# A change to a kernel

A Trainium2 kernel in raw Bass. Each change is traced through the code before it is run; then its result is given, and at the end why.

## The inputs

From the reference program:

~~~python
D_MODEL = 1024
BATCH = 1
SEQ = 256
DEPTH = 1
CHUNK = 64
MIX_WIDTH = D_MODEL
ATT_WIDTH = D_MODEL // 2
HD = 64
N_Q = ATT_WIDTH // HD
N_KV = 2
GROUP = N_Q // N_KV
ML_WIDTH = MIX_WIDTH - ATT_WIDTH
ML_H = 4
ML_D = ML_WIDTH // ML_H
CONV_W = 4
ROPE_THETA = 10000.0
ATT_Q_W = N_Q * HD
ATT_KV_W = N_KV * HD
IN_SIZES = (ATT_Q_W, ATT_KV_W, ATT_KV_W, ML_WIDTH, ML_WIDTH, ML_WIDTH, ML_WIDTH, ML_H, ML_H)
IN_WIDTH = ATT_Q_W + 2 * ATT_KV_W + 4 * ML_WIDTH + 2 * ML_H
N_MEM = 256
MEM_HEADS = 4
MEM_HD = D_MODEL // MEM_HEADS
N_EXPERTS = 32
TOP_K = 4
D_FF = D_MODEL
SWIGLU_LIMIT = 7.0
SWIGLU_ALPHA = 1.702
MOE_BLOCK = 256
DEEPNORM_ALPHA = (2.0 * DEPTH) ** 0.25
DEEPNORM_BETA = (8.0 * DEPTH) ** -0.25
LN_EPS = 1e-5
kernel_name = 'hybrid_swa_mlstm_moe_encoder_layer'
_drawn_inputs = setup_inputs
def setup_inputs(seed: int = 0) -> dict:
    key = jax.random.key(seed)
    ks = iter(jax.random.split(key, 32))
    nrm = lambda shape: jax.random.normal(next(ks), shape, jnp.float32)
    L = DEPTH
    beta = DEEPNORM_BETA
    col_scale = np.concatenate([
        np.ones(ATT_Q_W + ATT_KV_W), np.full(ATT_KV_W, beta),
        np.ones(2 * ML_WIDTH), np.full(ML_WIDTH, beta), np.ones(ML_WIDTH + 2 * ML_H)]).astype(np.float32)
    return {
        'x': nrm((BATCH, SEQ, D_MODEL)),
        'mem': nrm((BATCH, N_MEM, D_MODEL)),
        'w_in': nrm((L, D_MODEL, IN_WIDTH)) * (D_MODEL ** -0.5) * jnp.asarray(col_scale),
        'conv_w': nrm((L, CONV_W, 2 * ML_WIDTH)) * (CONV_W ** -0.5),
        'conv_b': 0.02 * nrm((L, 2 * ML_WIDTH)),
        'attn_sinks': 0.5 * nrm((L, N_Q)),
        'b_igate': 0.1 * nrm((L, ML_H)),
        'b_fgate': jnp.linspace(3.0, 6.0, ML_H)[None, :] + 0.1 * nrm((L, ML_H)),
        'mlstm_norm_w': 1.0 + 0.02 * nrm((L, ML_WIDTH)),
        'w_out': nrm((L, MIX_WIDTH, D_MODEL)) * (MIX_WIDTH ** -0.5) * beta,
        'ln1_g': 1.0 + 0.02 * nrm((L, D_MODEL)),
        'ln1_b': 0.02 * nrm((L, D_MODEL)),
        'w_cq': nrm((L, D_MODEL, D_MODEL)) * (D_MODEL ** -0.5),
        'w_ck': nrm((L, D_MODEL, D_MODEL)) * (D_MODEL ** -0.5),
        'w_cv': nrm((L, D_MODEL, D_MODEL)) * (D_MODEL ** -0.5) * beta,
        'w_co': nrm((L, D_MODEL, D_MODEL)) * (D_MODEL ** -0.5) * beta,
        'ln2_g': 1.0 + 0.02 * nrm((L, D_MODEL)),
        'ln2_b': 0.02 * nrm((L, D_MODEL)),
        'w_router': nrm((L, D_MODEL, N_EXPERTS)) * (D_MODEL ** -0.5),
        'b_router': 0.01 * nrm((L, N_EXPERTS)),
        'w_gu': nrm((L, N_EXPERTS, D_MODEL, 2 * D_FF)) * (D_MODEL ** -0.5) * beta,
        'b_gu': 0.02 * nrm((L, N_EXPERTS, 2 * D_FF)),
        'w_down': nrm((L, N_EXPERTS, D_FF, D_MODEL)) * (D_FF ** -0.5) * beta,
        'b_down': 0.02 * nrm((L, N_EXPERTS, D_MODEL)),
        'ln3_g': 1.0 + 0.02 * nrm((L, D_MODEL)),
        'ln3_b': 0.02 * nrm((L, D_MODEL)),
    }
def setup_inputs(seed=0):
    import zlib
    import numpy as np
    out = dict(_drawn_inputs(seed))
    spreads = {}
    factors = {'conv_b': 8.0,
     'attn_sinks': 56.068,
     'b_igate': 64.0,
     'mlstm_norm_w': 23.522,
     'b_router': 7.414,
     'b_gu': 8.0,
     'b_down': 6.277,
     'ln3_g': 8.03,
     'ln3_b': 7.986}
    for name, (base, spread) in spreads.items():
        noise = np.random.default_rng([zlib.crc32(name.encode()), seed]).standard_normal(out[name].shape)
        drawn = base * np.exp(spread * noise) if base else spread * noise
        out[name] = __import__('jax').numpy.asarray(drawn.astype(out[name].dtype))
    for name, factor in factors.items():
        out[name] = (out[name] * factor).astype(out[name].dtype)
    return out
~~~

## The kernel

This version passes the check below. Parts that the changes do not touch are left out, as marked.

~~~python
from contextlib import ExitStack
import concourse.bass as bass
from concourse import mybir
F32 = mybir.dt.float32
BF16 = mybir.dt.bfloat16
I32 = mybir.dt.int32
U32 = mybir.dt.uint32
ALU = mybir.AluOpType
ACT = mybir.ActivationFunctionType
AX_X = mybir.AxisListType.X
P = 128
D = 1024
SEQ = 256
TT = SEQ // P
KT = D // P
CHUNK = 64
NCHUNK = SEQ // CHUNK
HD = 64
# ... lines 19 to 27 left out
N_EXP = 32
TOP_K = 4
# ... lines 30 to 32 left out
DEEPNORM_ALPHA = 2.0 ** 0.25
# ... lines 34 to 41 left out
SLOTS = 32
GROUPS = P // SLOTS
Q = D // GROUPS
MAX_PASSES = N_EXP + (SEQ * TOP_K) // (SLOTS + 1) + 2
# ... lines 46 to 48 left out
SLOT = 4096
# ... lines 50 to 57 left out
UNIT_SLOT = [6, 4, 0, 8, 10, 2]
# ... lines 59 to 65 stand in the diff
def front_slot(piece):
    n = PIECES.index(piece)
    return n % FRONT_SLOTS, n // FRONT_SLOTS + (n % FRONT_SLOTS > 0)
def layer_program(nc, x, memT, x_kv, w_mq, w_in, conv_p, early, early_par, late, w_out, ln_p, ln2_cols, w_cq, w_ck, w_cv, w_co,
                  w_router, b_router, w_gu, b_gu, w_down, b_down, out):
    with ExitStack() as ctx:
        def sb(name, shape, dt=F32):
            return ctx.enter_context(nc.sbuf_tensor(name, shape, dt))
        def sem(name):
            return ctx.enter_context(nc.semaphore(name))
        ring = sb("ring", [P, RING * SLOT])
        res = sb("res", [P, TT, D])
# ... lines 78 to 86 stand in the diff
            return ring[:, i * SLOT:(i + 1) * SLOT]
# ... lines 88 to 97 left out
        tT = S11[:, 0:half].rearrange("p (k t) -> p k t", k=KT)
        lnp = S11[:, half:SLOT]
# ... lines 100 to 127 left out
        sinks, bgate, normw = (early_c[:, E_PAR:E_PAR + 8], early_c[:, E_PAR + 8:E_PAR + 16],
# ... lines 129 to 134 stand in the diff
        bdown3 = route_c[:, 0:4 * P].bitcast(BF16)
        iota = late_c[:, L_IOTA:L_IOTA + SLOTS]
        key_row = late_c[:, L_KEYROW:L_KEYROW + N_EXP]
        rank_at = late_c[:, L_RANK:L_RANK + N_EXP]
        thresholds = late_c[:, L_THR:L_THR + SEQ // SLOTS]
# ... lines 140 to 179 left out
        xg = wk[:, 0:256].rearrange("p (b g s) -> p b g s", b=2, g=GROUPS)
        xg_second = sm[:, 0:256].rearrange("p (b g s) -> p b g s", b=2, g=GROUPS)
# ... lines 182 to 189 left out
        sgm = wk[:, 1664:1664 + Q]
        actT = wk[:, 1920:1920 + 2 * P].rearrange("p (b g s) -> p b g s", b=2, g=GROUPS)
        bdown_parts = wk[:, 1152:1152 + D // 2].bitcast(BF16)
# ... lines 193 to 199 stand in the diff
        onehot = wk[:, 2176:2432].rearrange("p (j e) -> p j e", j=8)
# ... lines 201 to 203 left out
        own_count, keys, beaten, placed, pos_row, earlier, npass_row, npass_own = (wk[:, 512 + 32 * i:544 + 32 * i] for i in range(8))
# ... lines 205 to 213 left out
        first, last = wk[:, 2960:2961], wk[:, 2961:2962]
# ... lines 215 to 218 left out
        logits = wk[:, 3296:3360].rearrange("p (t e) -> p t e", t=TT)
        top8 = wk[:, 3104:3120].rearrange("p (t k) -> p t k", t=TT)
        idx8 = wk[:, 3120:3136].bitcast(U32).rearrange("p (t k) -> p t k", t=TT)
        eg = wk[:, 3144:3152].rearrange("p (t k) -> p t k", t=TT)
        rmax = wk[:, 3152:3154]
# ... lines 224 to 227 left out
        selm = wk[:, 3232:3296].rearrange("p (t e) -> p t e", t=TT)
# ... lines 229 to 244 left out
        asum = sm[:, 188:204].rearrange("p (t h) -> p t h", t=TT)
        asnk = sm[:, 204:220].rearrange("p (t h) -> p t h", t=TT)
        lst = sm[:, 220:244].rearrange("p (t c s) -> p t c s", t=TT, c=2)
        lag = sm[:, 244:248].rearrange("p (t s) -> p t s", t=TT)
# ... lines 249 to 259 stand in the diff
        sums_ready, third_ready, values_ready = sem("sums_ready"), sem("third_ready"), sem("values_ready")
# ... lines 261 to 267 left out
        router_landed, bdown_landed = sem("router_landed"), sem("bdown_landed")
        ln_landed = [sem(f"ln{i}_landed") for i in range(1, 4)]
# ... lines 270 to 281 left out
        var_ready, lnlog_ready, normed = sem("var_ready"), sem("lnlog_ready"), sem("normed")
# ... lines 283 to 285 left out
        rmax_ready, rexp_ready, sel_ready, rank_ready = sem("rmax_ready"), sem("rexp_ready"), sem("sel_ready"), sem("rank_ready")
        tables_ready = sem("tables_ready")
# ... lines 288 to 297 stand in the diff
        gcl_ready, sgm_ready, act_ready = sem("gcl_ready"), sem("sgm_ready"), sem("act_ready")
        scT_done, scT_ready, aT_done, aT_ready = sem("scT_done"), sem("scT_ready"), sem("aT_done"), sem("aT_ready")
        y_ready, scattered = sem("y_ready"), sem("scattered")
        xrows_ready, xgT_done = sem("xrows_ready"), sem("xgT_done")
# ... lines 302 to 305 left out
        weighted, spread_ready, scale_ready, shifted = sem("weighted"), sem("spread_ready"), sem("scale_ready"), sem("shifted")
        def columns(w, c0, n):
# ... lines 308 to 318 left out
        UNITS = ["akav", "mq", "mk", "aq", "ck0", "ck1", "cvA", "hmT", "pv",
# ... lines 320 to 323 left out
        taken = {u: pair_taken[i % 2] for i, u in enumerate(UNITS)}
        TAKEN_BEFORE = {u: sum(TAKES[w] for w in UNITS[i % 2:i:2]) for i, u in enumerate(UNITS)}
        def unit_banks(u):
            p_ = PAIR_COUNT[u][0]
            return psum[2 * p_], psum[2 * p_ + 1]
        def wait_unit(eng, u):
            eng.wait_ge(pair_ready[PAIR_COUNT[u][0]], PAIR_COUNT[u][1])
        def wait_piece_used(eng, piece):
# ... lines 332 to 343 left out
            else:
# ... lines 345 to 350 stand in the diff
            for i in range(HEAD):
                kk = slice(HEAD_K * i, HEAD_K * i + HEAD_K)
                sp.dma_start(head[:, kk, :], x_kv[:, kk, :]).then_inc(head_landed[i], 16)
            def load_piece(n, piece):
# ... lines 355 to 358 left out
                sp.dma_start(slot_view(s, width), columns(w, c0, width)).then_inc(slot_landed[s], 16)
# ... lines 360 to 373 left out
            def load_unit(e, u, i):
# ... lines 375 to 380 stand in the diff
                e, c = FILL_ORDER[n]
                s = chunk_slot(e, c)
                if n < RING:
# ... lines 384 to 391 left out
                    elif s == 10:
# ... lines 393 to 400 stand in the diff
                src = w_gu[bass.ds(e, 1), i].rearrange("o p n -> (o p) n") if i < 2 else w_down[bass.ds(e, 1)].rearrange("o p n -> (o p) n")
# ... lines 402 to 447 left out
            sp.dma_start(ln3p, ln_p[2:3].to_broadcast([P, 2 * D])).then_inc(ln_landed[2], 16)
            sp.wait_ge(last_ready, 1)
            sp.dma_start(out[P:2 * P, 0:512], res[:, 1, 0:512]).then_inc(stored, 16)
# ... lines 451 to 453 left out
            sp.dma_start(out[P:2 * P, 512:D], res[:, 1, 512:D]).then_inc(stored, 16)
            sp.wait_ge(final_ready, 2)
            sp.dma_start(out[0:P, 512:D], normal_rows[:, 512:D]).then_inc(stored, 16)
            sp.wait_ge(stored, 32 * TT)
        @block.gpsimd
        def _(pool):
            steps_done = [0]
            def link(ins):
                steps_done[0] += 1
                ins.then_inc(pool_step, 1)
                pool.wait_ge(pool_step, steps_done[0])
            nc.gpsimd.memset(ones, 1.0).then_inc(zero_done, 1)
# ... lines 466 to 471 stand in the diff
            pool.wait_ge(parts_ready, 1)
# ... lines 473 to 488 left out
            nc.gpsimd.memset(lnm, 0.0).then_inc(bdown_split, 1)
# ... lines 490 to 513 left out
            link(tt(values[1][0], values[1][1], stage4, add))
# ... lines 515 to 524 stand in the diff
        def _(pe):
            mm = nc.tensor.matmul
            def open_unit(u):
                i = UNITS.index(u)
                if i > 1:
                    wait_taken(pe, UNITS[i - 2])
                return unit_banks(u)
            def close_unit(u, ins):
                ins.then_inc(pair_ready[PAIR_COUNT[u][0]], 1)
# ... lines 534 to 562 left out
            for k in range(KT):
# ... lines 564 to 566 left out
                for t in range(TT):
                    ins = mm(b1[:, VG * t:VG * t + VG], xk[:, k, t * P:(t + 1) * P], w[:, k, P:KV_W], start=k == 0 and t == 0, stop=k == KT - 1,
                             skip_group_check=True)
# ... lines 570 to 747 left out
            pe.wait_ge(router_scaled, 1)
# ... lines 749 to 776 left out
            def transpose_half(t, i, bank):
                for k in range(4 * i, 4 * i + 4):
                    ins = nc.tensor.transpose(bank[:, (k % 4) * P:(k % 4) * P + P], res[:, t, k * P:(k + 1) * P], ident)
# ... lines 780 to 791 stand in the diff
# ... lines 792 to 804 left out
            close_unit("x2T0", transpose_half(0, 1, b[1]))
            pe.wait_ge(co_sums, 4)
            last_product(Y, by_k(attended[1][1]), co_t4)
# ... lines 808 to 827 stand in the diff
            mm(psum[4][:, 32:64], strict, selm[:, 1, :], start=False, stop=True).then_inc(rank_ready, 1)
            for t in range(TT):
                ins = mm(psum[7][:, 32:64], ones, selm[:, t, :], start=t == 0, stop=t == 1)
# ... lines 831 to 833 left out
            def strip(bank, g):
# ... lines 835 to 843 stand in the diff
                ins.then_inc(gath_done, 1)
            def transpose_gathered():
                for b in range(2):
                    ins = nc.tensor.transpose(psum[5][:, b * P:(b + 1) * P], xrows.rearrange("p (q b) -> p b q", b=2)[:, b, :], ident)
                ins.then_inc(xgT_done, 1)
            def scatter(end=False):
                for t in range(TT):
                    for d in range(2):
                        r = slice(64 * d, 64 * d + 64)
                        ins = mm(psum[2 * t + d][:], scatT[r, t * P:(t + 1) * P], ysb[r, :], start=False, stop=end,
                                 skip_group_check=True)
# ... lines 855 to 858 left out
            wait_taken(pe, "logit")
# ... lines 860 to 867 left out
            def gate_and_up(bank, rows, words, c):
                w = words.rearrange("p (j n) -> p j n", j=2)
                for kk in range(2):
                    for g in range(GROUPS):
                        ins = mm(hidden(bank, g), rows[:, kk, c, :], half_columns(w[:, kk, :], g), start=False, stop=2 * c + kk == KT - 1,
                                 skip_group_check=True)
# ... lines 874 to 1033 left out
            with pe.Fori(heavy_turn + 1, LOOPS - 1) as it:
                for u in range(UNROLL):
# ... lines 1036 to 1041 stand in the diff
                all_passes(LOOPS - 1, u, ending=u == UNROLL - 1)
            total = pe.snap(passes, min_val=1, max_val=MAX_PASSES)
            pe.wait_ge(y_ready, total + 1)
            pe.wait_ge(scT_ready, total + 1)
            scatter(end=True)
            shifts = ln3p[:, D:2 * D]
            pe.wait_ge(ln_landed[2], 16)
# ... lines 1049 to 1055 stand in the diff
        @block.scalar
        def _(act_e):
            steps_done = [0]
            af = nc.scalar.activation
            def link(ins):
                steps_done[0] += 1
                ins.then_inc(act_step, 1)
                act_e.wait_ge(act_step, steps_done[0])
            act_e.dma_start(convp[:], conv_p).then_inc(conv_landed, 16)
            act_e.wait_ge(head_landed[HEAD - 1], 16)
            act_e.dma_start(early_c[:, E_PAR:E_W], early_par.rearrange("(o n) -> o n", o=1).to_broadcast([P, E_W - E_PAR])).then_inc(par_landed, 16)
# ... lines 1067 to 1077 left out
            af(av[CHUNK:P, 2, :], vals[0:CHUNK, 1, :], ACT.Copy).then_inc(taken["akav"], 1)
            wait_taken(act_e, "akav")
            SWAP = [(32 * i, 32 * (i ^ 1)) for i in range(4)]
            for d, o in SWAP:
                af(akrot[d:d + 32, :], akT[o:o + 32, CHUNK:], ACT.Copy).then_inc(krot_ready, 1)
            act_e.wait_ge(slot_landed[front_slot("mq")[0]], 16)
            act_e.dma_start(late_c[:], late[:, 0:L_W]).then_inc(late_landed, 16)
            act_e.dma_start(strict, late[:, L_STRICT:L_STRICT + P]).then_inc(late_landed, 16)
            for i in range(3):
# ... lines 1087 to 1093 stand in the diff
            af(sigq[:, 4:8], mkT, ACT.Sigmoid).then_inc(sig_ready, 1)
            nc.scalar.preload_act_table_set(EXP_LN)
            def take_T(u, dst, which=(0, 1)):
                wait_unit(act_e, u)
                for i in which:
                    af(dst[:, 2 * i:2 * i + 2, :], unit_banks(u)[i][:].rearrange("p (m t) -> p m t", m=2), ACT.Copy).then_inc(taken[u], 1)
            take_T("aq", aqT)
            act_e.wait_ge(mask_ready, TT)
            for b, s in enumerate((0, 0, 1)):
                for h in range(ML_H):
                    row = psum[6][:, h * P:(h + 1) * P] if b == 1 else masked[:, s, h, :]
                    af(decay[:, b, h, :], row, ACT.Exp, bias=csrc[:, s, h:h + 1], scale=-1.0).then_inc(decay_ready, 1)
            act_e.wait_ge(fm_ready, 1)
            af(dmin, fm, ACT.Exp, scale=-1.0).then_inc(dmin_ready, 1)
            act_e.wait_ge(decay_ready, 12)
            wait_taken(act_e, "aq")
            for d, o in SWAP:
                af(qrot[d:d + 32], aqT[o:o + 32], ACT.Copy).then_inc(qrot_ready, 1)
# ... lines 1112 to 1115 left out
            def copy_values(t, bank):
                af(mv1[:, t, :, 0:P], bank[:].rearrange("p (h d) -> p h d", h=ML_H), ACT.Copy).then_inc(mo_copied, 1)
            act_e.wait_ge(mo_product, 1)
            af(sigo[:, 0, :], psum[2][:], ACT.Copy).then_inc(mo_copied, 1)
            for t in range(TT):
                act_e.wait_ge(sco_ready, t + 1)
                for i in range(2):
                    af(prob[:, t, 4 * i:4 * i + 4, :], psum[4 + 2 * t + i][:].rearrange("p (h k) -> p h k", h=4), ACT.Copy,
                       scale=float(HD) ** -0.5).then_inc(sco_read, 1)
# ... lines 1125 to 1154 left out
            def rstd(first, t):
                act_e.wait_ge(var_ready, first + t + 1)
                link(af(lnt[:, 8 + t:9 + t], lag[:, t, 1:2], ACT.Ln, bias=epsc))
                af(lrs[:, t:t + 1], lnt[:, 8 + t:9 + t], ACT.Exp, scale=-0.5).then_inc(lnlog_ready, 1)
            def take_transposed(u, t, halves):
                wait_unit(act_e, u)
                for i in halves:
                    af(tT[:, 4 * i:4 * i + 4, t * P:(t + 1) * P], unit_banks(u)[i][:].rearrange("p (k t) -> p k t", k=4), ACT.Copy).then_inc(taken[u], 1)
            act_e.wait_ge(wo_product, 4)
            act_e.dma_start(lnp, ln_p[0:1].to_broadcast([P, 2 * D])).then_inc(ln_landed[0], 16)
# ... lines 1165 to 1172 left out
            def copy_query(t, i, bank):
                af(queries[t][i], bank[:].rearrange("p (m t) -> p m t", m=4), ACT.Copy).then_inc(cq_copied, 1)
# ... lines 1175 to 1189 left out
            for h in range(MEM_H):
                act_e.wait_ge(cpT_ready, h + 1)
                af(cPT[:, :, h, :], psum[4 + h][:].rearrange("p (m t) -> p m t", m=2), ACT.Copy).then_inc(cpT_read, 1)
# ... lines 1193 to 1216 stand in the diff
            act_e.wait_ge(tables_ready, 1)
# ... lines 1218 to 1220 left out
            def sigmoid(j):
                act_e.wait_ge(gcl_ready, j + 1)
                af(sgm, gcl, ACT.Sigmoid, scale=SWIGLU_ALPHA).then_inc(sgm_ready, 1)
# ... lines 1224 to 1250 stand in the diff
                one_pass(j)
# ... lines 1252 to 1266 left out
            af(rstd_last, ident, ACT.Copy, scale=lrs[:, 0:1]).then_inc(spread_ready, 1)
            for i in range(2):
                act_e.wait_ge(shifted, i + 1)
                af(normal_rows[:, 512 * i:512 * i + 512], psum[6 + i][:], ACT.Copy).then_inc(final_ready, 1)
        @block.vector
        def _(dve):
            steps_done = [0]
            v = nc.vector
            def link(ins):
                steps_done[0] += 1
                ins.then_inc(dve_step, 1)
                dve.wait_ge(dve_step, steps_done[0])
            def bc(ap, shape):
                return ap.to_broadcast(shape)
# ... lines 1281 to 1379 left out
            for b in range(3):
# ... lines 1381 to 1390 stand in the diff
                    link(v.memset(prob[0:CHUNK, 0, :, 0:CHUNK], -BIG))
# ... lines 1392 to 1394 left out
                v.tensor_tensor(prob[:, t], prob[:, t], bc(amax[:, t].rearrange("p (h o) -> p h o", o=1), [P, N_Q, P]), ALU.subtract).then_inc(pmax_ready, 1)
# ... lines 1396 to 1402 left out
            for t in range(TT):
# ... lines 1404 to 1407 left out
                v.tensor_tensor(prob[:, t], prob[:, t], bc(asum[:, t].rearrange("p (h o) -> p h o", o=1), [P, N_Q, P]), ALU.mult).then_inc(prob_ready, 1)
            def add_values(t, bank):
                vals = mv1[:, t, :, 0:P]
                v.tensor_tensor(vals, vals, bank[:].rearrange("p (h d) -> p h d", h=ML_H), ALU.add).then_inc(mo_added, 1)
# ... lines 1412 to 1624 left out
            dve.wait_ge(co_added, 6)
# ... lines 1626 to 1633 stand in the diff
            dve.wait_ge(co_added, 8)
            link(half_statistics(1, 1))
            v.bn_aggr(lag[:, 1, :], lst[:, 1].rearrange("p c s -> p (c s)")).then_inc(var_ready, 1)
            dve.wait_ge(var_ready, TT + 2)
            dve.wait_ge(low_ready, 1)
# ... lines 1639 to 1671 stand in the diff
            count_row = psum[7][:, 32:64]
            link(v.tensor_tensor(steps, bc(count_row[:, 0:1], [P, SEQ // SLOTS]), thresholds, ALU.is_gt))
# ... lines 1674 to 1678 left out
            link(v.tensor_scalar(beaten, keys, key_own, None, ALU.is_gt))
# ... lines 1680 to 1690 stand in the diff
            halves = thresholds.rearrange("p (o i two) -> p o i two", o=1, two=2)
            v.tensor_tensor(steps_of[:, :, :, 0], bc(count_row.rearrange("p (e o) -> p e o", o=1), [P, N_EXP, SEQ // SLOTS // 2]),
                            bc(halves[:, :, :, 0], [P, N_EXP, SEQ // SLOTS // 2]), ALU.is_gt)
            link(v.tensor_tensor(steps_of[:, :, :, 1], bc(rounding.rearrange("p (e o) -> p e o", o=1), [P, N_EXP, SEQ // SLOTS // 2]),
# ... lines 1695 to 1715 left out
            v.tensor_scalar(nwt[:, 12:13], rel[:, 0:1], 0.0, None, ALU.mult).then_inc(y_ready, 1)
# ... lines 1717 to 1745 left out
            def passes_till(place, least):
# ... lines 1747 to 1753 stand in the diff
                    ins.then_inc(dve_step, 1)
                    dve.wait_ge(dve_step, j * STEPS + (loop_base + count[0]))
# ... lines 1756 to 1761 stand in the diff
                dve.wait_ge(sgm_ready, j + 1)
                chain(v.tensor_tensor(sgm, sgm, gcl, ALU.mult))
                v.scalar_tensor_tensor(out=act, in0=ucl, scalar=1.0, in1=sgm, op0=ALU.add, op1=ALU.mult).then_inc(act_ready, 1)
                dve.wait_ge(aT_done, j + 1)
                v.tensor_copy(actT, psum[4][:, 0:2 * P].rearrange("p (b g s) -> p b g s", b=2, g=GROUPS)).then_inc(aT_ready, 1)
                dve.wait_ge(scT_done, j + 1)
                dve.wait_ge(hot_ready, j + 2)
                mark_gates(chain)
# ... lines 1770 to 1788 stand in the diff
            tail = [0]
            def link(ins):
                tail[0] += 1
                ins.then_inc(tail_step, 1)
                dve.wait_ge(tail_step, tail[0])
            for t in range(TT):
# ... lines 1795 to 1798 left out
                v.bn_aggr(lag[:, t, :], lst[:, t].rearrange("p c s -> p (c s)")).then_inc(var_ready, 1)
            dve.wait_ge(ln_landed[2], 16)
# ... lines 1801 to 1807 left out
            newton(lrs, lag[:, :, 1], 2, nwt[:, 8:10]).then_inc(scale_ready, 1)
# ... lines 1809 to 1816 left out
def tables():
# ... lines 1818 to 1829 left out
    late = np.zeros((P, L_STRICT + P), f)
# ... lines 1831 to 1838 left out
    late[:, L_RANK:L_RANK + N_EXP] = np.array(RANK_AT, f)[None, :]
    late[:, L_THR:L_THR + SEQ // SLOTS] = np.arange(SEQ // SLOTS)[None, :] * SLOTS
    late[:, L_THR] = -1.0
    late[:, L_KEY] = np.tile(keys, GROUPS)
# ... lines 1843 to 1848 stand in the diff
    import numpy as np
    import concourse.bacc as bacc
    from concourse.bass_utils import run_bass_kernel_spmd
    early, late = tables()
# ... lines 1853 to 1860 left out
    arrays = {
        "x": lay(x[0]), "memT": lay(mem[0].T), "x_kv": x_kv, "w_mq": w_mq, "w_in": lay(w_in),
        "conv_p": lay(conv.reshape(CONV_W + 1, 8, P).transpose(2, 1, 0)),
        "early": early,
# ... lines 1865 to 1871 stand in the diff
    }
    arrays = {f"in_{k}": np.asarray(a) for k, a in arrays.items()}
# ... lines 1874 to 1879 left out
~~~

## The check

Each version is built for the chip and then run in the instruction-level simulator with its race detector on. The run must end, and the outputs must be finite and agree with the reference within bounds. A version can fail by a data race, a semaphore race, a deadlock, NaN or inf, wrong values, a read of memory that it has not written, or a refusal by the build. The simulator fills memory that was never written with NaN and refuses most reads of bytes that still belong to an earlier tile.

## Change 1, to the kernel above

~~~diff
--- before.py
+++ after.py
@@ -59,7 +59,7 @@
 FILL_ORDER = [(0, 2), (0, 0), (0, 1), (0, 4), (0, 5), (0, 3), (1, 1), (1, 2), (1, 0), (1, 4), (1, 5), (1, 3)]
 E_TRI, E_COS, E_SIN, E_NEG, E_POS, E_PAR = 0, 128, 384, 640, 768, 896
 E_W = E_PAR + 8 + 8 + ML_W
-L_ID, L_IOTA, L_KEYROW, L_RANK, L_THR, L_KEY, L_E, L_SEL, L_AID, L_W = 0, 128, 192, 224, 256, 264, 265, 266, 268, 396
+L_ID, L_IOTA, L_KEYROW, L_RANK, L_THR, L_KEY, L_E, L_SEL, L_AID, L_STACK, L_ALPHA, L_W = 0, 128, 192, 224, 256, 264, 265, 266, 268, 396, 428, 432
 L_STRICT = L_W
 ROWS = 3 * 8
 L_EVEN = L_STRICT + P
@@ -78,9 +78,10 @@
         late_c = sb("late_c", [P, L_W])
         route_c = sb("route_c", [P, 4 * P])
         brow = sb("brow", [P, N_EXP])
+        shift_rows = sb("shift_rows", [P, Q])
         convp = sb("convp", [P, 8, CONV_W + 1])
         bgu3 = sb("bgu3", [P, 2 * D_FF], BF16)
-        sm = sb("sm", [P, 400])
+        sm = sb("sm", [P, 318])
         wk = sb("wk", [P, 3424])
         psum = [ctx.enter_context(nc.psum_tensor(f"bank{i}", [P, 512], F32)) for i in range(8)]
         def slot_words(i):
@@ -129,6 +130,8 @@
                                early_c[:, E_PAR + 16:E_PAR + 16 + ML_W])
         ident = late_c[:, L_ID:L_ID + P]
         scaled_ident = late_c[:, L_AID:L_AID + P]
+        stack_ident = late_c[:, L_STACK:L_STACK + N_EXP]
+        alpha_of = late_c[:, L_ALPHA:L_ALPHA + GROUPS]
         first_sel = late_c[:, L_SEL:L_SEL + 1]
         ones, strict = route_c[:, 0:P], route_c[:, P:2 * P]
         router_w = route_c[:, 2 * P:4 * P].rearrange("p (k e) -> p k e", k=KT)
@@ -193,7 +196,7 @@
         bdown_raw, bdown_rest = S9[:, D:2 * D], S8[:, 0:D]
         bias_w = wk[:, 0:256].rearrange("p (k e) -> p k e", k=KT)
         router_sums, router_rows = wk[:, 256:320], wk[:, 320:384]
-        rstd_diag = wk[:, 1664:1664 + P]
+        router_strips = wk[:, 0:2 * P]
         others = wk[:, 448:512].rearrange("p (t e) -> p t e", t=TT)
         shift = wk[:, 384:448].rearrange("p (t e) -> p t e", t=TT)
         ysb = wk[:, 2176:2688]
@@ -249,11 +252,12 @@
         lrs = sm[:, 248:250]
         cmax = sm[:, 250:258]
         csum = sm[:, 258:266]
-        lnt = sm[:, 266:282]
-        nwt = sm[:, 282:298]
-        epsc = sm[:, 298:299]
-        ln2g, ln2b = sm[:, 300:300 + KT], sm[:, 308:308 + KT]
-        lnm = sm[:, 316:318]
+        lnt = sm[:, 266:276]
+        nwt = sm[:, 276:292]
+        epsc = sm[:, 292:293]
+        ln2g, ln2b = sm[:, 294:294 + KT], sm[:, 302:302 + KT]
+        shift_cols = sm[:, 310:318].rearrange("p (b g) -> p b g", b=2)
+        lnm = sm[:, 286:288]
         unit_landed = [sem(f"unit_landed{i}") for i in range(UNROLL * UNITS_PER_EXPERT)]
         slot_landed = {i: sem(f"slot_landed{i}") for i in (*range(FRONT_SLOTS), *range(FRONT_SLOTS, RING, 2))}
         cq_product, cq_sums, cq_copied, cq_added = sem("cq_product"), sem("cq_sums"), sem("cq_copied"), sem("cq_added")
@@ -288,10 +292,11 @@
         order_ready = sem("order_ready")
         co_product, co_sums, co_added = sem("co_product"), sem("co_sums"), sem("co_added")
         low_ready, low_taken = sem("low_ready"), sem("low_taken")
-        rstd_ready, x2_ready, router_scaled = sem("rstd_ready"), sem("x2_ready"), sem("router_scaled")
+        rstd_ready, router_scaled = sem("rstd_ready"), sem("router_scaled")
         osel_ready, bias_used = sem("osel_ready"), sem("bias_used")
         centred, scaled_rows, lnm_ready = sem("centred"), sem("scaled_rows"), sem("lnm_ready")
-        high_ready, high_taken = sem("high_ready"), sem("high_taken")
+        strips_done, strips_taken = sem("strips_done"), sem("strips_taken")
+        shift_zeroed, shift_landed = sem("shift_zeroed"), sem("shift_landed")
         bdown_split, bdown_moved = sem("bdown_split"), sem("bdown_moved")
         chunk_used = [sem(f"chunk_used{c}") for c in range(EXP_CHUNKS)]
         hot_ready, hotg_ready, gath_done, xg_ready = sem("hot_ready"), sem("hotg_ready"), sem("gath_done"), sem("xg_ready")
@@ -345,6 +350,7 @@
                 wait_unit(eng, piece)
         def wait_taken(eng, u):
             eng.wait_ge(taken[u], TAKEN_BEFORE[u] + TAKES[u])
+        logit_sums = psum[7][:, 2 * N_EXP:4 * N_EXP]
         block = ctx.enter_context(nc.Block())
         @block.sync
         def _(sp):
@@ -375,6 +381,9 @@
                 at = UNIT_SLOT[u * UNITS_PER_EXPERT + i] * SLOT
                 src = w_gu[bass.ds(e, 1), i].rearrange("o p n -> (o p) n") if i < 2 else w_down[bass.ds(e, 1)].rearrange("o p n -> (o p) n")
                 sp.dma_start(ring[:, at:at + 2 * SLOT], src).then_inc(unit_landed[u * UNITS_PER_EXPERT + i], 16)
+            sp.wait_ge(shift_zeroed, 1)
+            for i in range(GROUPS):
+                sp.dma_start(shift_rows[32 * i:32 * i + 1, :], ln_p[1:2, D + Q * i:D + Q * i + Q]).then_inc(shift_landed, 16)
             for n in range(UNROLL * EXP_CHUNKS):
                 if n == LATE_AT:
                     load_piece(PIECES.index(LATE_PIECE), LATE_PIECE)
@@ -393,8 +402,7 @@
                         sp.wait_ge(cpT_ready, MEM_H)
                     else:
                         wait_unit(sp, "logit")
-                        sp.wait_ge(x2_ready, 1)
-                        sp.wait_ge(high_ready, 1)
+                        sp.wait_ge(centred, 3)
                 load_piece_of_expert(e, c)
             def load_last_pieces(e, i, used):
                 at = UNIT_SLOT[UNITS_PER_EXPERT + i]
@@ -466,6 +474,7 @@
             nc.gpsimd.memset(av[0:CHUNK, 0, :], 0.0)
             nc.gpsimd.memset(akT[:, 0:CHUNK], 0.0)
             nc.gpsimd.memset(epsc, LN_EPS)
+            nc.gpsimd.memset(shift_rows[:], 0.0).then_inc(shift_zeroed, 1)
             nc.gpsimd.memset(mv1[:, :, :, P:P + 1], 1.0)
             nc.gpsimd.memset(bgu_raw, 0.0).then_inc(zero_done, 1)
             pool.wait_ge(bgu_landed, 48)
@@ -515,10 +524,6 @@
             link(tt(values[1][1], values[1][1], stage5, add))
             wait_taken(pool, "cvB2")
             tt(values[0][1], values[0][1], stage3, add).then_inc(values_ready, 1)
-            low_cols = res[:, 1, 0:512]
-            pool.wait_ge(ln_landed[1], 16)
-            pool.wait_ge(scaled_rows, 1)
-            nc.gpsimd.tensor_tensor(low_cols, low_cols, lnp[:, D:D + 512], ALU.add).then_inc(x2_ready, 1)
             pool.wait_ge(tables_ready, 1)
             nc.gpsimd.tensor_copy(bdown3, bdown_parts).then_inc(bdown_moved, 1)
         @block.tensor
@@ -780,12 +785,19 @@
                 return ins
             def router(t, i, bank):
                 for k in range(4 * i, 4 * i + 4):
-                    ins = mm(bank[:, t * N_EXP:(t + 1) * N_EXP], tT[:, k, t * P:(t + 1) * P], router_w[:, k, :], start=k == 0, stop=k == KT - 1)
+                    f = slice(N_EXP * (k % 4), N_EXP * (k % 4) + N_EXP)
+                    ins = mm(bank[f, 0:P], router_w[:, k, :], tT[:, k, t * P:(t + 1) * P], start=i == 0, stop=i == 1, skip_group_check=True)
                 return ins
+            def sum_strips(t):
+                pe.wait_ge(strips_taken, t + 1)
+                return mm(logit_sums[:, t * N_EXP:(t + 1) * N_EXP], router_strips[:, t * P:(t + 1) * P], stack_ident, start=True, stop=True)
             def open_sum(t, d):
                 mm(psum[2 * t + d][:], no_rows[:, 0:P], no_rows, start=True, stop=False, skip_group_check=True)
             def add_rows(t, d):
                 mm(psum[2 * t + d][:], scaled_ident, res[:, t, d * 512:(d + 1) * 512], start=False, stop=False, skip_group_check=True)
+                for i in range(2):
+                    mm(psum[2 * t + d][:, Q * i:Q * i + Q], alpha_of[:, 2 * d + i:2 * d + i + 1].to_broadcast([P, P]), shift_rows[:], start=False, stop=False,
+                       skip_group_check=True)
             last_product(X, by_k(attended[0][0]), co_quarter[0][0])
             wait_taken(pe, "oT1")
             last_product(Y, by_k(attended[0][1]), co_quarter[1][0])
@@ -808,20 +820,17 @@
             pe.wait_ge(co_added, 6)
             b = open_unit("x2T1")
             transpose_half(1, 0, b[0]).then_inc(low_ready, 1)
-            lg = open_unit("logit")[0]
-            router(0, 0, lg)
-            router(0, 1, lg)
+            lg = open_unit("logit")
+            router(0, 0, lg[0])
+            router(0, 1, lg[0]).then_inc(strips_done, 1)
             pe.wait_ge(co_added, 8)
             close_unit("x2T1", transpose_half(1, 1, b[1]))
             pe.wait_ge(low_taken, 1)
-            router(1, 0, lg)
+            router(1, 0, lg[1])
+            sum_strips(0)
             wait_taken(pe, "x2T1")
-            close_unit("logit", router(1, 1, lg))
-            mm(psum[5][:], ident, lnp[:, D + 512:2 * D], start=True, stop=False)
-            pe.wait_ge(spread_ready, 1)
-            pe.wait_ge(centred, 2)
-            mm(psum[5][:], rstd_diag, res[:, 1, 512:D], start=False, stop=True).then_inc(high_ready, 1)
-            pe.wait_ge(normed, TT + 1)
+            router(1, 1, lg[1]).then_inc(strips_done, 1)
+            close_unit("logit", sum_strips(1))
             pe.wait_ge(sel_ready, 1)
             mm(psum[4][:, 0:32], strict, selm[:, 0, :], start=True, stop=True)
             mm(psum[4][:, 32:64], ones, selm[:, 0, :], start=True, stop=False)
@@ -835,9 +844,8 @@
                 return psum[bank][SLOTS * g:SLOTS * g + SLOTS, :]
             def gather(first=False):
                 for t in range(TT):
-                    if first and t == 1:
-                        pe.wait_ge(x2_ready, 1)
-                        pe.wait_ge(high_taken, 1)
+                    if first:
+                        pe.wait_ge(scaled_rows, 2 * t + 1)
                     for g in range(GROUPS):
                         ins = mm(strip(6, g)[:, 0:Q], hot[:, t, :], res[:, t, Q * g:Q * g + Q],
                                  start=t == 0, stop=t == 1, skip_group_check=True)
@@ -1036,6 +1044,7 @@
                     all_passes(it, u)
             for u in range(UNROLL):
                 if u == UNROLL - 1:
+                    pe.wait_ge(shift_landed, 16 * GROUPS)
                     for t in range(TT):
                         for d in range(2):
                             add_rows(t, d)
@@ -1049,7 +1058,7 @@
             for i in range(2):
                 mm(psum[6 + i][:], ident, shifts[:, 512 * i:512 * i + 512], start=True, stop=False)
             keep_warm(5)
-            pe.wait_ge(spread_ready, 2)
+            pe.wait_ge(spread_ready, 1)
             for i in range(2):
                 pe.wait_ge(weighted, i + 1)
                 mm(psum[6 + i][:], rstd_last, res[:, 0, 512 * i:512 * i + 512], start=False, stop=True).then_inc(shifted, 1)
@@ -1087,7 +1096,7 @@
                 act_e.dma_start(bgu_raw[N_EXP * i:N_EXP * (i + 1), :], b_gu).then_inc(bgu_landed, 16)
             act_e.dma_start(router_w, w_router.rearrange("(k p) n -> p k n", p=P)).then_inc(router_landed, 16)
             act_e.dma_start(brow[:], b_router.rearrange("(o n) -> o n", o=1).to_broadcast([P, N_EXP])).then_inc(router_landed, 16)
-            act_e.dma_start(sm[:, 300:300 + 2 * KT], ln2_cols).then_inc(router_landed, 16)
+            act_e.dma_start(sm[:, 294:294 + 3 * KT], ln2_cols).then_inc(router_landed, 16)
             wait_taken(act_e, "mq")
             af(sigq[:, 0:4], mqT, ACT.Sigmoid).then_inc(sig_ready, 1)
             wait_taken(act_e, "mk")
@@ -1193,24 +1202,26 @@
             take_T("oT0", tT[:, 0:4])
             take_T("oT1", tT[:, 4:8])
             act_e.wait_ge(co_product, 4)
-            act_e.dma_start(lnp, ln_p[1:2].to_broadcast([P, 2 * D])).then_inc(ln_landed[1], 16)
+            act_e.dma_start(lnp[:, 0:D], ln_p[1:2, 0:D].to_broadcast([P, D])).then_inc(ln_landed[1], 16)
             rstd(TT, 0)
             take_transposed("x2T0", 0, (0, 1))
             act_e.wait_ge(low_ready, 1)
             af(tT[:, 0:4, P:2 * P], unit_banks("x2T1")[0][:].rearrange("p (k t) -> p k t", k=4), ACT.Copy).then_inc(low_taken, 1)
-            rstd(TT, 1)
+            act_e.wait_ge(strips_done, 1)
+            af(router_strips[:, 0:P], unit_banks("logit")[0][:, 0:P], ACT.Copy).then_inc(strips_taken, 1)
             wait_unit(act_e, "x2T1")
             af(tT[:, 4:8, P:2 * P], unit_banks("x2T1")[1][:].rearrange("p (k t) -> p k t", k=4), ACT.Copy).then_inc(taken["x2T1"], 1)
-            act_e.wait_ge(centred, 1)
+            rstd(TT, 1)
+            act_e.wait_ge(strips_done, 2)
+            af(router_strips[:, P:2 * P], unit_banks("logit")[1][:, 0:P], ACT.Copy).then_inc(strips_taken, 1)
+            act_e.wait_ge(centred, 2)
             act_e.wait_ge(rstd_ready, 2)
+            af(res[:, 0, :], res[:, 0, :], ACT.Copy, scale=lrs[:, 0:1]).then_inc(scaled_rows, 1)
             af(res[:, 1, 0:512], res[:, 1, 0:512], ACT.Copy, scale=lrs[:, 1:2]).then_inc(scaled_rows, 1)
-            af(rstd_diag, ident, ACT.Copy, scale=lrs[:, 1:2]).then_inc(spread_ready, 1)
-            act_e.wait_ge(high_ready, 1)
-            af(res[:, 1, 512:D], psum[5][:], ACT.Copy).then_inc(high_taken, 1)
+            act_e.wait_ge(centred, 3)
+            af(res[:, 1, 512:D], res[:, 1, 512:D], ACT.Copy, scale=lrs[:, 1:2]).then_inc(scaled_rows, 1)
             act_e.wait_ge(gath_done, 1)
             af(xrows, psum[6][:, 0:Q], ACT.Copy).then_inc(xrows_ready, 1)
-            act_e.wait_ge(xgT_done, 1)
-            af(wk[:, 0:2 * P], psum[5][:, 0:2 * P], ACT.Copy).then_inc(xg_ready, 1)
             act_e.wait_ge(rmax_ready, 1)
             for t in range(TT):
                 af(eg[:, t, :], top8[:, t, 0:TOP_K], ACT.Exp, bias=rmax[:, t:t + 1], accum_out=rsum[:, t:t + 1]).then_inc(rexp_ready, 1)
@@ -1224,27 +1235,25 @@
             def gates(j):
                 act_e.wait_ge(scT_done, j + 1)
                 af(scatT, psum[7][:, 0:SEQ], ACT.Copy).then_inc(scT_ready, 1)
-            def gathered(j, columns):
+            def gathered(j):
                 act_e.wait_ge(gath_done, j + 1)
                 af(xrows, psum[6][:, 0:Q], ACT.Copy).then_inc(xrows_ready, 1)
-                act_e.wait_ge(xgT_done, j + 1)
-                af(columns, psum[5][:, 0:2 * P], ACT.Copy).then_inc(xg_ready, 1)
             def rows_out(j):
                 act_e.wait_ge(chunk_used[5], j + 1)
                 af(ysb, psum[7][:], ACT.Copy).then_inc(y_ready, 1)
             def one_pass(j):
                 sigmoid(j)
                 gates(j)
-                gathered(j + 1, wk[:, 0:2 * P])
+                gathered(j + 1)
                 rows_out(j)
             def two_passes(j):
-                gathered(j + 1, sm[:, 0:2 * P])
+                gathered(j + 1)
                 gates(j)
                 sigmoid(j)
                 sigmoid(j + 1)
                 rows_out(j)
                 gates(j + 1)
-                gathered(j + 2, wk[:, 0:2 * P])
+                gathered(j + 2)
                 rows_out(j + 1)
             till_first = passes_till(0, 1)
             with act_e.Fori(0, till_first) as j:
@@ -1381,10 +1390,9 @@
                 v.scalar_tensor_tensor(out=decay[:, b], in0=psum[5 + b][:].rearrange("p (h t) -> p h t", h=ML_H), scalar=float(P) ** -0.5,
                                        in1=decay[:, b], op0=ALU.mult, op1=ALU.mult).then_inc(wts_ready, 1)
             def newton(y, var, n, tmp):
-                link(v.tensor_tensor(tmp, y, y, ALU.mult))
-                link(v.scalar_tensor_tensor(out=tmp, in0=var, scalar=epsc, in1=tmp, op0=ALU.add, op1=ALU.mult))
-                link(v.tensor_scalar(tmp, tmp, -0.5, 1.5, ALU.mult, ALU.add))
-                return v.tensor_tensor(y, y, tmp, ALU.mult)
+                link(v.scalar_tensor_tensor(out=tmp, in0=var, scalar=epsc, in1=y, op0=ALU.add, op1=ALU.mult))
+                link(v.scalar_tensor_tensor(out=tmp, in0=tmp, scalar=-0.5, in1=y, op0=ALU.mult, op1=ALU.mult))
+                return v.scalar_tensor_tensor(out=y, in0=tmp, scalar=1.5, in1=y, op0=ALU.add, op1=ALU.mult)
             def window_softmax(t):
                 dve.wait_ge(sco_read, 2 * t + 2)
                 if t == 0:
@@ -1626,8 +1634,8 @@
             half_statistics(1, 0)
             wait_unit(dve, "x2T0")
             dve.wait_ge(ln_landed[1], 16)
-            link(v.scalar_tensor_tensor(out=res[:, 0, :], in0=res[:, 0, :], scalar=lag[:, 0, 0:1], in1=lnp[:, 0:D], op0=ALU.subtract, op1=ALU.mult))
-            v.scalar_tensor_tensor(out=res[:, 0, :], in0=res[:, 0, :], scalar=lrs[:, 0:1], in1=lnp[:, D:2 * D], op0=ALU.mult, op1=ALU.add).then_inc(normed, 1)
+            v.scalar_tensor_tensor(out=res[:, 0, :], in0=res[:, 0, :], scalar=lag[:, 0, 0:1], in1=lnp[:, 0:D], op0=ALU.subtract,
+                                   op1=ALU.mult).then_inc(centred, 1)
             dve.wait_ge(co_product, 7)
             dve.wait_ge(co_added, 7)
             add_product(1, 1, Y).then_inc(co_added, 1)
@@ -1639,33 +1647,30 @@
             v.scalar_tensor_tensor(out=res[:, 1, 0:512], in0=res[:, 1, 0:512], scalar=lag[:, 1, 0:1], in1=lnp[:, 0:512], op0=ALU.subtract,
                                    op1=ALU.mult).then_inc(centred, 1)
             fold(1)
+            def add_shift(j, columns):
+                dve.wait_ge(xgT_done, j + 1)
+                v.tensor_tensor(columns, psum[5][:, 0:2 * P].rearrange("p (b g s) -> p b g s", b=2, g=GROUPS),
+                                bc(shift_cols.rearrange("p b (g o) -> p b g o", o=1), [P, 2, GROUPS, SLOTS]), ALU.add).then_inc(xg_ready, 1)
+            wait_unit(dve, "logit")
+            for t in range(TT):
+                v.scalar_tensor_tensor(out=logits[:, t, :], in0=logit_sums[:, t * N_EXP:(t + 1) * N_EXP], scalar=lrs[:, t:t + 1], in1=shift[:, t, :],
+                                       op0=ALU.mult, op1=ALU.add).then_inc(taken["logit"], 1)
+            wait_taken(dve, "logit")
+            for t in range(TT):
+                ins = v.max(top8[:, t, :], logits[:, t, :])
+            link(ins)
+            link(v.memset(top8[:, :, TOP_K:8], 3.0e38))
+            for t in range(TT):
+                ins = v.match_replace(others[:, t, :], top8[:, t, :], logits[:, t, :], -3.0e38)
+            link(ins)
+            v.tensor_tensor(selm, others, logits, ALU.not_equal).then_inc(sel_ready, 1)
             wait_unit(dve, "x2T1")
             v.scalar_tensor_tensor(out=res[:, 1, 512:D], in0=res[:, 1, 512:D], scalar=lag[:, 1, 0:1], in1=lnp[:, 512:D], op0=ALU.subtract,
                                    op1=ALU.mult).then_inc(centred, 1)
-            wait_unit(dve, "logit")
-            for t in range(TT):
-                v.scalar_tensor_tensor(out=logits[:, t, :], in0=unit_banks("logit")[0][:, t * N_EXP:(t + 1) * N_EXP], scalar=lrs[:, t:t + 1], in1=shift[:, t, :],
-                                       op0=ALU.mult, op1=ALU.add).then_inc(taken["logit"], 1)
-            wait_taken(dve, "logit")
-            for t in range(TT):
-                ins = v.max(top8[:, t, :], logits[:, t, :])
-            link(ins)
-            link(v.memset(top8[:, :, TOP_K:8], 3.0e38))
-            for t in range(TT):
-                ins = v.match_replace(others[:, t, :], top8[:, t, :], logits[:, t, :], -3.0e38)
-            link(ins)
-            v.tensor_tensor(selm, others, logits, ALU.not_equal).then_inc(sel_ready, 1)
-            for t in range(TT):
-                ins = v.max_index(idx8[:, t, :], top8[:, t, :], logits[:, t, :])
-            link(ins)
-            v.tensor_scalar(rmax, top8[:, :, 0], -1.0, None, ALU.mult).then_inc(rmax_ready, 1)
             dve.wait_ge(rank_ready, 1)
             rank = psum[4][:, 0:64].rearrange("p (t e) -> p t e", t=TT)
             link(v.tensor_tensor(hot, bc(rank[:, :, 0:1], [P, TT, SLOTS]), bc(iota.rearrange("p (o s) -> p o s", o=1), [P, TT, SLOTS]), ALU.is_equal))
             v.tensor_tensor(hot, hot, bc(selm[:, :, 0:1], [P, TT, SLOTS]), ALU.mult).then_inc(hot_ready, 1)
-            v.tensor_tensor(onehot.rearrange("p (t k) e -> p t k e", t=TT),
-                            bc(iota[:, 0:N_EXP].rearrange("p (o q e) -> p o q e", o=1, q=1), [P, TT, TOP_K, N_EXP]),
-                            bc(idx8[:, :, 0:TOP_K].rearrange("p t (k o) -> p t k o", o=1), [P, TT, TOP_K, N_EXP]), ALU.is_equal)
             link(v.tensor_copy(dest, rank))
             v.memset(nwt[:, 14:15], 0.0).then_inc(aT_ready, 1)
             dve.wait_ge(rank_ready, 2)
@@ -1680,11 +1685,19 @@
             link(v.reduce_sum(rank_own, beaten, AX_X))
             link(v.scalar_tensor_tensor(out=placed, in0=rank_at, scalar=rank_own, in1=iota[:, 0:N_EXP], op0=ALU.is_equal, op1=ALU.mult))
             link(v.reduce_sum(pos, placed, AX_X))
+            add_shift(0, xg)
             link(v.transpose(pos_row, bc(pos, [P, N_EXP])))
             link(v.scalar_tensor_tensor(out=placing[:, 2, :], in0=pos_row, scalar=e_col, in1=iota[:, 0:N_EXP], op0=ALU.is_equal, op1=ALU.mult))
             link(v.reduce_sum(at_place[:, 2:3], placing[:, 2, :], AX_X))
             link(v.transpose(placed_rows[:, 2 * N_EXP:3 * N_EXP], bc(at_place[0:N_EXP, 2:3], [N_EXP, N_EXP])))
             v.tensor_copy(eid_i[0:1, :], placed_rows[0:1, 2 * N_EXP:3 * N_EXP]).then_inc(order_ready, 1)
+            for t in range(TT):
+                ins = v.max_index(idx8[:, t, :], top8[:, t, :], logits[:, t, :])
+            link(ins)
+            v.tensor_scalar(rmax, top8[:, :, 0], -1.0, None, ALU.mult).then_inc(rmax_ready, 1)
+            v.tensor_tensor(onehot.rearrange("p (t k) e -> p t k e", t=TT),
+                            bc(iota[:, 0:N_EXP].rearrange("p (o q e) -> p o q e", o=1, q=1), [P, TT, TOP_K, N_EXP]),
+                            bc(idx8[:, :, 0:TOP_K].rearrange("p t (k o) -> p t k o", o=1), [P, TT, TOP_K, N_EXP]), ALU.is_equal)
             link(v.tensor_scalar(rounding, pos_row, float(HEAVY_AT), float(SLOTS), ALU.is_equal, ALU.mult))
             link(v.tensor_tensor(rounding, rounding, count_row, ALU.add))
             steps_of = over.rearrange("p e (i two) -> p e i two", two=2)
@@ -1747,7 +1760,7 @@
                 return dve.value_load(cum_i[0:1, place:place + 1], min_val=least, max_val=MAX_PASSES - N_EXP + least)
             STEPS = 7
             loop_base = steps_done[0]
-            def one_pass(j, bank=4):
+            def one_pass(j, bank=4, columns=None):
                 count = [0]
                 def chain(ins):
                     count[0] += 1
@@ -1756,6 +1769,8 @@
                 dve.wait_ge(gath_done, j + 1)
                 mark_tokens(chain)
                 sum_tokens()
+                if columns is not None:
+                    add_shift(j + 1, columns)
                 dve.wait_ge(chunk_used[3], j + 1)
                 v.tensor_scalar(gcl, psum[bank][:, 0:Q], LIMIT, None, ALU.min).then_inc(gcl_ready, 1)
                 chain(v.tensor_scalar(ucl, psum[bank][:, Q:2 * Q], LIMIT, -LIMIT, ALU.min, ALU.max))
@@ -1770,19 +1785,21 @@
                 dve.wait_ge(bias_used, j + 1)
                 mark_expert(chain)
                 assert count[0] == STEPS
+                if columns is None:
+                    add_shift(j + 1, xg)
             till_first = passes_till(0, 1)
             with dve.Fori(0, till_first) as j:
                 one_pass(j)
             till_second = passes_till(1, 3)
             with dve.Fori(till_first, till_second, 2) as j:
-                one_pass(j)
+                one_pass(j, columns=xg_second)
                 one_pass(j + 1, bank=6)
             till_heavy = passes_till(HEAVY_AT - 1, HEAVY_AT + 1)
             with dve.Fori(till_second, till_heavy) as j:
                 one_pass(j)
             past_heavy = passes_till(HEAVY_AT, HEAVY_AT + 3)
             with dve.Fori(till_heavy, past_heavy, 2) as j:
-                one_pass(j)
+                one_pass(j, columns=xg_second)
                 one_pass(j + 1, bank=6)
             with dve.Fori(past_heavy, passes_till(N_EXP - 1, N_EXP + 2)) as j:
                 one_pass(j)
@@ -1843,6 +1860,8 @@
     late[:, L_E] = np.tile(e, GROUPS)
     late[0:3 * N_EXP:N_EXP, L_SEL] = 1.0
     late[:, L_AID:L_AID + P] = np.eye(P) * DEEPNORM_ALPHA
+    late[:, L_STACK:L_STACK + N_EXP] = np.tile(np.eye(N_EXP), (GROUPS, 1))
+    late[np.arange(GROUPS) * SLOTS, L_ALPHA + np.arange(GROUPS)] = DEEPNORM_ALPHA
     return early, late
 def kernel(x, mem, w_in, conv_w, conv_b, attn_sinks, b_igate, b_fgate, mlstm_norm_w, w_out, ln1_g, ln1_b, w_cq, w_ck, w_cv, w_co,
            ln2_g, ln2_b, w_router, b_router, w_gu, b_gu, w_down, b_down, ln3_g, ln3_b):
@@ -1865,7 +1884,8 @@
         "early_par": np.concatenate([attn_sinks[0], b_igate[0], b_fgate[0], mlstm_norm_w[0]]),
         "late": late, "w_out": lay(w_out[0]),
         "ln_p": np.stack([np.concatenate([ln1_g[0], ln1_b[0]]), np.concatenate([ln2_g[0], ln2_b[0]]), np.concatenate([ln3_g[0], ln3_b[0]])]),
-        "ln2_cols": np.concatenate([ln2_g[0].reshape(KT, P).T, ln2_b[0].reshape(KT, P).T], axis=1),
+        "ln2_cols": np.concatenate([ln2_g[0].reshape(KT, P).T, ln2_b[0].reshape(KT, P).T,
+                                    ln2_b[0].reshape(GROUPS, P, 2).transpose(1, 2, 0).reshape(P, KT)], axis=1),
         "w_cq": lay(w_cq[0]), "w_ck": lay(w_ck[0]), "w_cv": lay(w_cv[0]), "w_co": lay(w_co[0]),
         "w_router": lay(w_router[0]), "b_router": lay(b_router[0]), "w_gu": lay(w_gu[0].reshape(N_EXP, 2, 2, P, 2, 2 * D_FF).transpose(0, 1, 3, 2, 4, 5).reshape(N_EXP, 2, P, 2 * SLOT)), "b_gu": lay(b_gu[0]),
         "w_down": lay(w_down[0].reshape(N_EXP, 2, 2, P, 2, D).transpose(0, 3, 1, 2, 4, 5).reshape(N_EXP, P, 2 * SLOT)), "b_down": lay(b_down[0]),
~~~

### Trace

1. Inventory in diff order.
- Constants: `L_STACK` 396..427, `L_ALPHA` 428..431, `L_W` 432.
- SBUF: new `shift_rows` [128,256]; `sm` shrinks from 400 to 318 words with its tail repacked; `router_strips` at wk 0:256; `rstd_diag` removed.
- Semaphores: `x2_ready`, `high_ready`, `high_taken` removed; `strips_done`, `strips_taken`, `shift_zeroed`, `shift_landed` added.
- SP: four row DMAs; a slot guard becomes `centred` 3.
- Pool: a memset added, the low-half shift add removed.
- PE: router by column strips, `sum_strips` into psum[7], residual shift matmuls, gather waits.
- ACT: strip copies, three in-place scalings, the `xg` copies removed.
- DVE: Newton shortened, reordering, `add_shift`.
- Host: `late` and `ln2_cols` gain columns.

2. Space. The printed allocations come, in bytes, to: ring 12 × 16384 = 196608 (taking RING as 12, from UNIT_SLOT 10 plus two slots), res 8192, late_c 1728, route_c 2048, brow 128, shift_rows 1024, convp 160, bgu3 4096 if D_FF is 1024, sm 1272, wk 13696. The sum is 228952, against 229376 in 224 KiB. The old sum by the same list is 228112, already past the 208 KiB figure left after DMA scratch, so this build does not reserve that scratch in full. At most 424 bytes remain. An unseen allocation cannot be excluded.

3. Packing of `sm`: lnt 266:276, nwt 276:292, epsc 292, ln2g 294:302, ln2b 302:310, shift_cols 310:318. The DMA writes 294:318, 24 words, and the host array is 8+8+8 wide. `lnm` at 286:288 is nwt columns 10 and 11. Does a printed user touch those? Printed users are nwt 8:10, 12 and 14, and lnt up to 9. The `fold` body is left out, so no clash is shown.

4. Newton. tmp = (var+eps)y, then -0.5·tmp·y, then (tmp+1.5)y. This equals y(1.5 - 0.5(var+eps)y²). Both intermediate results are linked. `loop_base` is taken from the running count, so the lower link count carries through.

5. Router strips. For k = 0..3, `bank[f, 0:P]` is partitions 0, 32, 64, 96 with M=32 and start true; for k = 4..7 the same quadrants accumulate. The Trainium skill's PSUM page says clearing is per bank and quadrant, so start at k=1 does not harm the strip of k=0. Row 32g+e holds expert e's partial sum. `stack_ident` is four stacked 32×32 identities, so strips.T @ stack gives [token, expert]. Shapes [128,128] and [128,32] agree.

6. Could `logit_sums` at psum[7][:,64:128] overlap the strips in `lg[1]`? Units alternate over two pairs, while prob and the memory attention use banks 4..7 directly and `sigo` reads psum[2]. That places units in banks 0..3, though the PAIR_COUNT line is left out. The co products are finished before bank 7 is written, because PE waits `co_added` 8. `sum_strips(1)` with start clears bits, not the data of t=0. The count matmul on bank 7 comes after `sel_ready`, hence after DVE has read the sums.

7. Strip handshake. router(0,1) gives strips_done 1; ACT copies lg[0], giving strips_taken 1; sum_strips(0) waits 1. ACT then takes x2T1, does `rstd(TT, 1)`, waits strips_done 2 from router(1,1), and gives strips_taken 2. Is there a cycle? router(1,1) needs only x2T1 taken, which ACT does first. DVE's `fold(1)` needs ACT's rstd, which needs no later DVE step. ACT's wait for `centred` 2 is met before `fold(1)`. No cycle.

8. Who else owns wk 0:256? `bias_w` is there, read by DVE in the step that raises `router_scaled`, for which PE waits; strips_done follows that wait in PE order. `xg` is written by DVE only after xgT_done, behind both sum_strips on PE. Those ranges close.

9. Residual rows. centred goes 1 (t=0), 2 (low half of t=1), 3 (high half). ACT scales after 2, 2 and 3, giving scaled_rows 1, 2, 3. gather waits 2t+1: 1 for t=0 and 3 for t=1. The transposes that read res end before each centring: x2T0, low_ready and x2T1 are each waited. DVE reaches centred 3 before it waits rank_ready, so PE's chain is not circular.

10. Slot 11 reuse. tT readers end at unit "logit", and the ln2 scale readers end at centred 3. Pool no longer reads lnp, nor does PE's identity matmul, so dropping their waits removes no needed guard.

11. Shift for experts. xrows column c = 2q+b in group g is model column 256g+2q+b. The host reshape (GROUPS, P, 2).transpose(1,2,0) gives [q, b, g], matching shift_cols. `add_shift` operands are PSUM plus SBUF, one PSUM tensor only, with three free dims. Empty slots now hold the shift rather than 0, yet stay finite and get zero gates in scatT.

12. Residual shift. Partition 32g of shift_rows holds ln2_b[256g:256g+256]. alpha_of column g is nonzero only at row 32g. For d=1, i=1, g=3: output columns 256:512 of the d=1 bank, which is model column 768. Other rows are zeroed first; SP waits shift_zeroed, and PE waits 64 = 4×16, the full total, before use. The Pool memset precedes the bgu wait, so SP is not held by its own later work.

13. Pass loop. Does moving xg to DVE deadlock? In a pair, DVE marks tokens for j+1, then waits xgT_done j+2. ACT runs `gathered(j+1)` first and gives xrows; the old ACT also waited that transpose before gates and sigmoid, so it needed neither. In a single pass add_shift is last, and ACT reaches gathered(j+1) after sigmoid and gates, both already satisfied. Trip 0: xg_ready 1 comes from add_shift(0); j=0 gives 2. Pairs alternate xg_second then xg, as the removed ACT lines did. A PE wait on gcl_ready before that transpose would matter, but those lines are left out.

14. ACT no longer waits xgT_done before overwriting xrows. Its next copy waits the next gath_done, and gather reuses psum[6]; transposes ahead of it on PE finish first. The exact PE placement is unseen.

15. Moved `max_index`, rmax and onehot: logits and top8 keep their values across the printed lines. rmax_ready now follows add_shift(0); ACT provides xrows before waiting rmax_ready, so that also progresses. Final `spread_ready` is 1, since only rstd_last increments it.

16. No fault follows from the printed lines. The riskiest access is the DVE write of xg and xg_second in the loop, closed by `dve.wait_ge(xgT_done, j + 1)`. Residual risks are the tight space, the lnm alias and unseen PE waits. The forecast is a pass.

Verdict before the run: it passes the check (chance of passing: 77 in 100).

### Result

The version failed with a data race.

~~~text
PsumBankConflict: PSUM bank conflict (core 0): PE WRITE(bank5) and the earlier DVE READ(bank5) both use PSUM bank 5, partitions 0-31, and nothing orders them: the earlier instruction is DVE instruction #1292 and engine PE is only synchronized with DVE instructions through #1282.
Prior Instruction I-4161 : DVE TensorTensor wait:S[xgT_done]>=R[DVE_tmp_4135] out=[dt.float32@wk_set:[[3424, 128], [1, 256]]] in=[dt.float32@bank5_set:[[512, 128], [1, 256]], dt.float32@sm_set+310:[[318, 128], [1, 8], [0, 32]]] op=AluOpType.add  update:S[xg_ready]++1
Current Instruction I-2731 :  PE Matmult out=[dt.float32@bank5_set+256:[[512, 128], [1, 256]]] in=[dt.float32@late_c_set:[[432, 128], [1, 256]], dt.float32@late_c_set:[[432, 128], [1, 128]]] start_tensor_calc=True stop_tensor_calc=True tile_size=(128, 128) tile_position=(0, 0) 
~~~

## Trying a fix

The prior access, DVE #1292, is `add_shift` reading `psum[5][:, 0:2 * P]`; its register wait on `xgT_done` places it in the pass loops. The later access is a PE matmul of identity columns into bank 5, columns 256:512, likely `keep_warm`. PE is ordered only through DVE #1282. Formerly ACT read bank 5 inside `gathered`, then raised `y_ready` in `rows_out`, so PE's wait for `total + 1` also covered the last read. The change moved the read to DVE and removed ACT's `xgT_done` wait and copy, so `y_ready` no longer follows it. The columns of the last pass feed no product, so no printed PE wait counts `xg_ready` at `total + 1`. A repair that leaves PE's writes in bank 5 must order them after the read. Waiting for `xg_ready` in `gathered` restores the lost edge in every loop, while a wait in PE's tail would mend only that place. `add_shift(0)` already precedes `rmax_ready` and the second increment of `order_ready`.

~~~diff
--- before.py
+++ after.py
@@ -1239,4 +1239,5 @@
                 act_e.wait_ge(gath_done, j + 1)
                 af(xrows, psum[6][:, 0:Q], ACT.Copy).then_inc(xrows_ready, 1)
+                act_e.wait_ge(xg_ready, j + 1)
             def rows_out(j):
                 act_e.wait_ge(chunk_used[5], j + 1)
~~~

`y_ready` for a pass now follows DVE's bank 5 read of the next columns, so the closing `total + 1` wait covers the last one. Counts agree: `gathered(j + 1)` waits `j + 2`, which `add_shift(j + 1)` supplies. In a pair that addition precedes DVE's sigmoid wait; in a single pass ACT has already given sigmoid and gates. The main risk is a left-out PE step, above all `bias_used`, that needs a later ACT result, or another bank 5 write sooner ordered. A pass is likely. Chance of passing: 82 in 100.

The patched version passed the check.

The passing run confirms that ACT's wait in `gathered` orders the reported write after the read. That bank 5 belongs to `keep_warm` was a guess at a left-out body, so the place of the write in PE's tail is inferred as well. That no left-out PE step, such as the one behind `bias_used`, deadlocks with the new wait rests on the run and not on the printed lines. The patch cures the fault but orders more than the tail needs: in every single pass `rows_out(j)` now also stands behind DVE's closing `add_shift`, and in every pair `gates(j)` and both sigmoids stand behind the first `add_shift` and `rows_out(j + 1)` behind the second. The patched version was not run on a chip.

## Why change 1 failed

The deciding rule is that a PE write and a DVE read of one bank and quadrant need an order even at disjoint columns. It comes from the message and agrees with the Trainium skill's PSUM page: such an overlap raises `PSUM_COLLISION` and the run ends with status 1004. Before the change, ACT's copy preceded `rows_out` in its own queue. A chip would be harmed if the two overlap in time (not run).

The trace in hindsight. Step 16 went wrong: it named the right instruction, but only for its write of `xg` and `xg_second` and not for its read of bank 5, and closed it with `dve.wait_ge(xgT_done, j + 1)`. That wait only orders the read after the transpose that fills bank 5. It says nothing about the next PE write to the bank.

Step 13 checked the moved read for deadlock and never followed the last trip out of the loop. Step 15 counted the final `spread_ready`, whose wait stands directly below `keep_warm(5)`, without asking which bank that call might write or who had read it last.

If the write is that of `keep_warm(5)`, the printed tail left the gap open. PE waits for `y_ready`, `scT_ready` and `ln_landed[2]`, while the last `add_shift(j + 1, xg)` comes after `assert count[0] == STEPS` and signals only `xg_ready`. Step 14 looked at the dropped ACT wait on `xgT_done` only for `xrows`, and not for bank 5.

To carry over. When a PSUM read moves to another engine, list every later access by another engine to that bank and its quadrants, including warm-up matmuls after the loop, and check that each is ordered, directly or through another engine, after something the new reader signals on completing its last read or later. A wait signalled by the old reader's engine no longer covers it, unless that engine first waits, directly or through another engine, for the new reader.
